# Forward pass: gated linear recurrence, MLPs, attention and a three-branch block

A Trainium2 kernel in raw Bass, and a series of changes to it. Each change is traced through the code, then its result is given.

The kernel records instructions into one list per engine (`PE`, `A`, `V`, `G`, `SP`) and plays each list in its recorded order; each call names tokens of earlier instructions, and `wanted` turns them into semaphore waits. `Stream` loads weight chunks into five `RAW` slots, and `high` and `low` split a weight into two float32r parts, except for the names in `WHOLE`, whose matmuls read `RAW` directly. In the first block, `xr_mm` products go through PSUM banks of `MAIN`, are scaled by the RMS factor in `RS`, pass a four-tap convolution into `XC`, and feed the block matmuls, sigmoid gates, `decay` and `scan`. `XG` shares its bytes with `GL`, and `TH` shares its bytes with `XRP`, so the tokens in `ct`, `xth` and `xtl` also protect reuse. The `rate` list computes the per-channel constants `cneg` and `cpos` in `SMALL`, which the Exp in `decay` and the Tanh in `block_gates` read as per-partition scales.

## The inputs

The reference program's inputs, by name, type and shape:

~~~text
x: float32 [1, 256, 1024]
norm_mix_g: float32 [2, 1024]
norm_mlp_g: float32 [2, 1024]
final_norm_g: float32 [1024]
rec_w_in: float32 [1, 1024, 2048]
rec_conv_w: float32 [1, 4, 1024]
rec_conv_b: float32 [1, 1024]
rec_w_a: float32 [1, 4, 256, 256]
rec_b_a: float32 [1, 1024]
rec_w_x: float32 [1, 4, 256, 256]
rec_b_x: float32 [1, 1024]
rec_lambda: float32 [1, 1024]
rec_w_out: float32 [1, 1024, 1024]
att_w_in: float32 [1, 1024, 1736]
att_kv_norm_g: float32 [1, 128]
att_w_uk: float32 [1, 16, 64, 128]
att_w_uv: float32 [1, 16, 128, 64]
att_w_o: float32 [1, 1024, 1024]
rel_bias: float32 [32, 16]
mlp_w_up: float32 [2, 1024, 4096]
mlp_w_down: float32 [2, 4096, 1024]
c_2: float32 [1, 1024]
ctx_2: float32 [1, 256, 1024]
c_ctx_2: float32 [1024]
norm_g_2: float32 [1, 1024]
w_ada_2: float32 [1, 1024, 3072]
b_ada_2: float32 [1, 3072]
w_in_2: float32 [1, 1024, 8704]
q_norm_g_2: float32 [1, 64]
k_norm_g_2: float32 [1, 64]
rpb_2: float32 [1, 8, 15, 31]
conv_short_w_2: float32 [1, 3, 512]
conv_conf_w_2: float32 [1, 31, 512]
conv_conf_b_2: float32 [1, 512]
ln_conf_g_2: float32 [1, 512]
ln_conf_b_2: float32 [1, 512]
w_out_a_2: float32 [1, 512, 1024]
w_out_b_2: float32 [1, 512, 1024]
w_out_c_2: float32 [1, 512, 1024]
w_o_2: float32 [1, 1024, 1024]
~~~

## The kernel

This version passes the check below. Parts that the changes do not touch are left out, as marked.

~~~python
import math
import numpy as np
import concourse.bass as bass
from concourse import mybir
ACT = mybir.ActivationFunctionType
ALU = mybir.AluOpType
AX = mybir.AxisListType
F32 = mybir.dt.float32
F32R = mybir.dt.float32r
D = 1024
T = 256
EPS = 1e-6
FF = 4096
NEG = -1e30
NRAW = 5
NW = 6
AHEAD_H = 5
AHEAD_L = 4
XR_WHOLE = range(8)
VEC_COLS = (
    ("mix0", 8), ("mlp0", 8), ("mix1", 8), ("mlp1", 8), ("fin", 8),
    ("conv_w", 32), ("conv_b", 8), ("b_a", 8), ("b_x", 8), ("lam", 8),
    ("kvg", 1), ("g2", 8), ("b_ada", 24), ("qg", 1), ("kg", 1),
    ("short_w", 12), ("conf_w", 124), ("conf_b", 4), ("ln_g", 4), ("ln_b", 4),
)
CON_COLS = (("ident", 128), ("causal", 384), ("window", 64), ("sel", 2),
            ("i1024", 2), ("i128", 2), ("i512", 2), ("bucket", 384))
KEPT = 584
def columns(cols):
    at, n = {}, 0
    for name, c in cols:
        at[name] = (n, n + c)
        n += c
    return at, n
class Engine:
    def __init__(self, sem):
        self.sem, self.n, self.ops, self.known = sem, 0, [], {}
    def __call__(self, fn, *after, inc=True):
        waits = wanted(after, self.known)
        for sem, value, seen in waits:
            for s, v in seen.items():
                if self.known.get(s, 0) < v:
                    self.known[s] = v
        self.ops.append(([(s, v) for s, v, _ in waits], fn, inc))
        if not inc:
            return None
# ... lines 47 to 50 left out
    def play(self, engine):
        for waits, fn, inc in self.ops:
            for sem, value in waits:
                engine.wait_ge(sem, value)
            ins = fn(engine)
            if inc:
                ins.then_inc(self.sem, 1)
def wanted(after, known):
    best = {}
    todo = list(after)
    while todo:
        tok = todo.pop()
        if tok is None:
            continue
# ... lines 65 to 75 left out
class Ring:
    def __init__(self, items):
        self.items, self.i = [x if isinstance(x, Buf) else Buf(x) for x in items], -1
    def next(self):
        for _ in self.items:
            self.i = (self.i + 1) % len(self.items)
            b = self.items[self.i]
            if not b.busy:
                b.busy = True
                return b
        raise AssertionError("every buffer is in use")
    def held(self):
        return all(b.busy for b in self.items)
class Buf:
    def __init__(self, t):
        self.t, self.free, self.busy = t, (), False
    def done(self, *toks):
        self.free, self.busy = toks, False
# ... lines 94 to 96 left out
):
    semaphores = []
    def sem(name):
        semaphores.append(nc.alloc_semaphore(name))
        return semaphores[-1]
    PE, A, V, G = (Engine(sem(n)) for n in ("s_pe", "s_act", "s_dve", "s_pool"))
    SP = Engine(sem("s_sp"))
    VC, NVEC = columns(VEC_COLS)
    CC, NCON = columns(CON_COLS)
    top = [16512]
    END = 229344
    def place(name, shape, dt=F32, at=None):
        size = 4
        for s in shape[1:]:
            size *= s
        size = (size + 31) // 32 * 32
        if at is None:
            off = top[0]
            top[0] += size
        else:
            off = at[0]
            at[0] += size
        assert off + size <= END, (name, off + size - END)
        return nc.alloc_sbuf_tensor_at(name, list(shape), dt, offset=off)
    CON = place("sb_con", [128, KEPT])
    assert CC["bucket"][0] == KEPT
    VEC = place("sb_vec", [128, NVEC])
    RAW = [place(f"raw{i}", [128, 2048]) for i in range(NRAW)]
    WH = [place(f"wh{i}", [128, 1024], F32R) for i in range(NW)]
    WL = [place(f"wl{i}", [128, 1024], F32R) for i in range(NW)]
    X = place("x", [128, 8, 256])
    XH = place("xh", [128, 8, 256], F32R)
    XL = place("xl", [128, 8, 256], F32R)
    RS = place("rs", [128, 256])
    SQA = place("sqa", [128, 256])
    SQB = [place(f"sqb{i}", [128, 256]) for i in range(2)]
    SQX = place("sqx", [128, 256])
    TMP = Ring([place(f"tmp{i}", [128, 256]) for i in range(4)])
    NEGH = place("negh", [128, 32])
    TINY = place("tiny", [128, 64])
    ADA = place("ada", [128, 24])
    ADC = place("adc", [128, 16])
    SMALL = place("small", [128, 128])
    GX, GC, G0, LNH = (place(n, [128, 8]) for n in ("gx", "gc", "g0", "lnh"))
    HALF = top[0]
    top[0] += 16384
    ARENA = top[0]
    def vc(name, i=0, n=1):
        lo = VC[name][0] + i
        return VEC[:, lo:lo + n]
    def cc(name):
        return CON[:, CC[name][0]:CC[name][1]]
    ident = cc("ident")
    PSUM = [nc.alloc_psum_tensor(f"ps{i}", [128, 512], F32) for i in range(6)]
    PAIR = nc.alloc_psum_tensor("ps67", [128, 1024], F32)
    MAIN = Ring(PSUM[0:4])
    AUX = [Buf(p) for p in PSUM[4:6] + [PAIR[:, 0:512], PAIR[:, 512:1024]]]
    def act(out, in_, func, *after, scale=1.0, bias=0.0, accum=None):
        return A(lambda e: e.activation(out, in_, func, bias=bias, scale=scale, accum_out=accum), *after)
    def copy(out, in_, *after, scale=1.0):
        return A(lambda e: e.activation(out, in_, ACT.Copy, scale=scale), *after)
    def tt(out, a, b, op, *after, eng=V):
        return eng(lambda e: e.tensor_tensor(out, a, b, op=op), *after)
    def ts(out, a, s1, op0, *after, s2=None, op1=None, eng=V):
        if op1 is None:
            return eng(lambda e: e.tensor_scalar(out, a, s1, None, op0=op0), *after)
        return eng(lambda e: e.tensor_scalar(out, a, s1, s2, op0=op0, op1=op1), *after)
    def stt(out, a, s, b, op0, op1, *after, accum=None):
        return V(lambda e: e.scalar_tensor_tensor(out, a, s, b, op0=op0, op1=op1, accum_out=accum), *after)
    def mm(out, lhsT, rhs, *after, start=True, stop=True, inc=None):
        return PE(lambda e: e.matmul(out, lhsT, rhs, start=start, stop=stop), *after,
                  inc=stop if inc is None else inc)
    def transpose(out, in_, *after, inc=True):
        return PE(lambda e: e.matmul(out, in_, ident, is_transpose=True), *after, inc=inc)
    def f32(ap):
        return ap.bitcast(F32)
    dma_n = {}
    def dma(out, in_, s, *after, eng=SP):
        eng(lambda e: e.dma_start(out, in_).then_inc(s, 16), *after, inc=False)
        dma_n[s] = dma_n.get(s, 0) + 16
        return (s, dma_n[s], {**eng.known, s: dma_n[s]})
# ... lines 178 to 180 left out
    def pair(names, w, k0, c0, cols=256, nk=8):
        src = w[k0:k0 + nk * 128, c0:c0 + cols].rearrange("(k p) c -> p k c", p=128)
        n = nk * cols
        ci = len(chunks)
        chunks.append(([(slice(0, n), nk, src)], len(names)))
        for j, name in enumerate(names):
            def view(raw, j=j):
                return raw[:, 0:n].rearrange("p (k c) -> p k c", k=nk)[:, :, j * 128:(j + 1) * 128]
            uses.append((name, ci, view))
    def plan():
        for j in range(2):
            pair([f"xr{j}"], rec_w_in, 0, 1024 + j * 128, cols=128)
        for j in (5, 6, 7):
            pair([f"xr{2 * j - 8}", f"xr{2 * j - 7}"], rec_w_in, 0, j * 256)
        for j in range(4):
            pair([f"gate{2 * j}", f"gate{2 * j + 1}"], rec_w_in, 0, j * 256)
# ... lines 197 to 203 left out
        for j in range(2):
            src = w_in2[:, 1024 + j * 256:1280 + j * 256].rearrange("(k p) c -> p k c", p=128)
            chunks.append(([(slice(0, 2048), 8, src)], 2))
            for u in range(2):
                uses.append((f"v2.{j}.{u}", len(chunks) - 1, lambda raw, u=u: raw[:, u * 1024:(u + 1) * 1024]
                             .rearrange("p (k c) -> p k c", k=4)))
        for j in range(2):
# ... lines 211 to 220 left out
        for i, w in ((1, w_out_b), (0, w_out_a), (2, w_out_c)):
            for j in range(4):
                pair([f"m{i}.{2 * j}", f"m{i}.{2 * j + 1}"], w_in2, 0, 5632 + i * 1024 + j * 256)
                src = w[:, j * 256:(j + 1) * 256].rearrange("(k p) c -> p k c", p=128)
                chunks.append(([(slice(0, 1024), 4, src)], 1))
                uses.append((f"out{i}.{j}", len(chunks) - 1,
                             lambda raw: raw[:, 0:1024].rearrange("p (k c) -> p k c", k=4)))
        for j in range(4):
            pair([f"fo{2 * j}", f"fo{2 * j + 1}"], w_o2, 0, j * 256)
    def plan_mlp(l):
        for j in range(16):
            pair([f"up{l}.{2 * j}", f"up{l}.{2 * j + 1}"], mlp_up[l], 0, j * 256)
        for j in range(4):
            for k in range(4):
                pair([f"dn{l}.{2 * j}.{k}", f"dn{l}.{2 * j + 1}.{k}"], mlp_down[l], k * 1024, j * 256)
    def plan_att():
        src = att_w_in[:, 1536:1736].rearrange("(k p) c -> p k c", p=128)
        ci = len(chunks)
        chunks.append(([(slice(0, 1600), 8, src)], 2))
        def view(raw, lo, hi):
            return raw[:, 0:1600].rearrange("p (k c) -> p k c", k=8)[:, :, lo:hi]
        uses.append(("qi3", ci, lambda raw: view(raw, 0, 128)))
        uses.append(("kw", ci, lambda raw: view(raw, 128, 200)))
        pair(["c", "qi0"], att_w_in, 0, 1024)
        pair(["qi1", "qi2"], att_w_in, 0, 1280)
        ci = len(chunks)
        chunks.append(([(slice(0, 2048), 2, att_kv.rearrange("p (c k) -> p c k", c=2))], 2))
        for j, name in enumerate(("uk", "uv")):
            uses.append((name, ci, lambda raw, j=j: raw[:, j * 1024:(j + 1) * 1024].rearrange(
                "p (k c) -> p k c", k=8)))
        for j in range(4):
# ... lines 252 to 255 left out
    WHOLE = {f"xr{f}" for f in XR_WHOLE}
    split = [u for u in uses if u[0] not in WHOLE]
    whole = [u for u in uses if u[0] in WHOLE]
    class Stream:
        def __init__(self):
            self.loaded, self.highs, self.lows, self.taken = 0, 0, 0, 0
            self.tok = [None] * len(chunks)
            self.left = [c[1] for c in chunks]
            self.readers = [[] for _ in chunks]
            self.w = Ring(list(zip(WH, WL)))
            self.tiles = {}
        def load(self, limit=None):
            while self.loaded < (len(chunks) if limit is None else limit):
                c = self.loaded
                prev = c - NRAW
                if prev >= 0 and self.left[prev]:
                    return
                after = self.readers[prev] if prev >= 0 else ()
                s = s_raw[c % NRAW]
                for sl, nk, src in chunks[c][0]:
                    dst = RAW[c % NRAW][:, sl].rearrange("p (k c) -> p k c", k=nk)
                    self.tok[c] = dma(dst, src, s, after)
                self.loaded += 1
        def used(self, c, *toks):
            self.readers[c].extend(toks)
            self.left[c] -= 1
            self.load()
        def high(self):
            name, c, view = split[self.highs]
            assert c < self.loaded
            b = self.w.next()
            b.raw = view(RAW[c % NRAW])
            nk, cols = b.raw.shape[1], b.raw.shape[2]
            b.H, b.L = (x[:, 0:nk * cols].rearrange("p (k c) -> p k c", k=nk) for x in b.t)
            b.th = copy(b.H, b.raw, self.tok[c], b.free)
            self.tiles[self.highs] = b
            self.highs += 1
        def low(self):
            b = self.tiles[self.lows]
            b.tl = tt(b.L, b.raw, f32(b.H), ALU.subtract, b.th, b.free)
            self.used(split[self.lows][1], b.th, b.tl)
            self.lows += 1
        def take(self, name):
            i = self.taken
            assert split[i][0] == name, (split[i][0], name)
            ahead_h = min(AHEAD_H, 1 + i // 2)
            ahead_l = min(AHEAD_L, ahead_h)
            while self.highs < min(i + ahead_h + 1, len(split)):
                if self.highs > i and self.w.held():
                    break
                self.high()
                if self.lows < min(i + ahead_l + 1, self.highs - 1):
                    self.low()
            while self.lows < min(i + ahead_l + 1, self.highs):
                self.low()
            self.taken += 1
            return self.tiles.pop(i)
        def take_whole(self, name):
            n, c, view = whole.pop(0)
            assert n == name, (n, name)
            return view(RAW[c % NRAW]), self.tok[c], c
    s_in = sem("s_in")
    s_con = sem("s_con")
    s_x = [sem(f"s_x{i}") for i in range(4)]
    xv = xT.rearrange("(t p) n -> p t n", p=128)
    ws = Stream()
    ws.load(1)
    t_in = dma(VEC[:], vec[:], s_in)
    t_x = [dma(X[:, 2 * i:2 * i + 2], xv[:, 2 * i:2 * i + 2], s_x[i]) for i in range(4)]
    ws.load(2)
    t_con = dma(CON[:], con[:, 0:KEPT], s_con)
    ws.load(4)
    RIW = place("riw", [128, 4, 2, 2, 256], at=[HALF])
    s_ri = [sem(f"s_ri{n}") for n in range(4)]
    t_ri = []
    for n in range(4):
        for m, w in enumerate((rec_w_a, rec_w_x)):
            t = dma(RIW[:, n, m], w[n].rearrange("(j p) i -> p j i", p=128), s_ri[n])
        t_ri.append(t)
        if n == 1:
            ws.load(5)
    ws.load()
    t_negh = G(lambda e: e.memset(NEGH[:], -0.5))
    def tile_mm(out, w, xh, xl, xth, xtl, order=range(8), free=(), start=True, stop=True, keep=False, first=0):
        n = len(order)
        tok = None
        for i, k in enumerate(order):
            wi = first + i
            mm(out, w.H[:, wi], xh[:, k], w.th, xth[k], free, start=start and i == 0, stop=False)
# ... lines 345 to 350 left out
    VAR, RST = TINY[:, 0:2], TINY[:, 2:4]
    class Rms:
        def __init__(self, squared=False, dst=None):
            self.t_acc, self.t_last, self.phase, self.squared, self.dst = None, None, 0, squared, dst
            self.tok = self.tok2 = None
        def add(self, t, src, tok):
            if t == 0:
                self.t_acc = act(SQA[:], src, ACT.Square, tok, state["sqa"])
                return
            b = SQB[t % 2]
            ts_ = act(b[:], src, ACT.Square, tok, state["sqb"][t % 2])
            if t < 7:
                self.t_acc = tt(SQA[:], SQA[:], b[:], ALU.add, ts_, self.t_acc)
                state["sqb"][t % 2] = self.t_acc
            else:
                self.t_last = ts_
        def step(self):
            self.phase += 1
            if self.phase == 1:
                p = AUX[0]
                inv = cc("i1024")
                for b in range(2):
                    o = p.t[:, 2 * b:2 * b + 2]
                    mm(o, SQA[:, b * 128:(b + 1) * 128], inv, self.t_acc, t_con, p.free, start=True, stop=False)
                    tok = mm(o, SQB[1][:, b * 128:(b + 1) * 128], inv, self.t_last, start=False, stop=True)
                state["sqa"] = tok
                state["sqb"][1] = tok
                tv = ts(VAR, p.t[:, 0:4:2], EPS, ALU.add, tok, state["tiny"])
                p.done(tv)
                self.t_rst = tt(RST, VAR, NEGH[:, 0:2], ALU.pow, tv, t_negh, state["rstok"], eng=G)
                state["tiny"] = self.t_rst
            elif self.phase == 2:
                p = AUX[1]
                for b in range(2):
                    tok = mm(p.t[:, b * 128:(b + 1) * 128], RST[:, b:b + 1].to_broadcast([128, 128]), ident,
                             self.t_rst, p.free, t_con)
                state["rstok"] = tok
                if self.squared:
                    self.tok2 = act(RS[:], p.t[:, 0:256], ACT.Square, tok, state["rs"])
                    p.done(self.tok2)
                elif self.dst is not None:
                    self.tok = copy(self.dst[:], p.t[:, 0:256], tok)
                    p.done(self.tok)
                else:
                    self.tok = copy(RS[:], p.t[:, 0:256], tok, state["rs"])
                    p.done(self.tok)
        @property
        def ready(self):
            return self.phase >= 2
    xth, xtl = [None] * 8, [None] * 8
    xt = [t_x[t // 2] for t in range(8)]
    x_free = [()]
    def scale_split(t, gain):
        xth[t] = copy(XH[:, t], X[:, t], xt[t], x_free[0], t_in, scale=gain)
        xtl[t] = stt(XL[:, t], X[:, t], gain, f32(XH[:, t]), ALU.mult, ALU.subtract, xth[t], x_free[0])
    def add_to_x(t, src, tok, rms, gain):
        xt[t] = tt(X[:, t], X[:, t], src, ALU.add, tok, xt[t], xth[t], xtl[t])
        scale_split(t, gain)
        rms.add(t, X[:, t], xt[t])
        return xt[t]
    s_out = sem("s_out")
    ov = outT.rearrange("(t p) n -> p t n", p=128)
    def out_tile(t):
        dma(ov[:, t], X[:, t], s_out, xt[t])
    def run(n, mmf, evac, rms, need_rs=True):
        pend = []
        for i in range(n):
            pend.append((i, mmf(i)))
            if rms and not rms.ready:
                rms.step()
            if not need_rs or rms is None or rms.ready:
                for p in pend:
                    evac(*p)
                pend = []
        assert not pend
    at = [ARENA]
    XRP = place("xrp", [128, 8, 260], at=at)
    XC = place("xc", [128, 8, 256], at=at)
    YH = place("yh", [128, 8, 256], F32R, at=at)
    YL = place("yl", [128, 8, 256], F32R, at=at)
    GL = place("gl", [128, 8, 256], at=at)
    RR = place("rr", [128, 8, 256], at=at)
    II = place("ii", [128, 8, 256], at=at)
    XG = GL
    TH = XRP[:, :, 0:256]
    t_pad = G(lambda e: e.memset(XRP[:, :, 0:3], 0.0))
    rms = Rms()
    xgt = [None] * 8
    for t in range(8):
        xgt[t] = ts(XG[:, t], X[:, t], vc("mix0", t), ALU.mult, t_x[t // 2], t_in)
    for t in range(8):
        rms.add(t, X[:, t], xt[t])
    def xg_split(t):
        xth[t] = copy(XH[:, t], XG[:, t], xgt[t])
        xtl[t] = tt(XL[:, t], XG[:, t], f32(XH[:, t]), ALU.subtract, xth[t])
    S = [SMALL[:, 8 * i:8 * i + 8] for i in range(11)]
    lam = vc("lam", 0, 8)
    cneg, cpos, t_c = S[9], S[10], None
    rate = [
        lambda q: stt(S[0], lam, -1.0, lam, ALU.mult, ALU.max, t_in),
        lambda q: act(S[1], S[0], ACT.Exp, q, scale=-1.0),
        lambda q: ts(S[2], S[1], 2.0, ALU.add, q),
        lambda q: V(lambda e: e.reciprocal(S[3], S[2]), q),
        lambda q: tt(S[4], S[1], S[3], ALU.mult, q),
        lambda q: tt(S[5], S[4], S[4], ALU.mult, q),
        lambda q: ts(S[6], S[5], 1.0 / 13, ALU.mult, q),
    ] + [
        lambda q, n=n: stt(S[6], S[6], 1.0 / n, S[5], ALU.add, ALU.mult, q) for n in (11, 9, 7, 5, 3)
    ] + [
        lambda q: stt(S[6], S[6], 1.0, S[4], ALU.add, ALU.mult, q),
        lambda q: ts(S[7], lam, -1.0, ALU.mult, q, s2=0.0, op1=ALU.max),
        lambda q: stt(S[8], S[6], 2.0, S[7], ALU.mult, ALU.add, q),
        lambda q: ts(S[9], S[8], -8.0, ALU.mult, q),
        lambda q: ts(S[10], S[8], 8.0, ALU.mult, q),
    ]
    for part in rate:
        t_c = part(t_c)
    ct = [None] * 8
    def xr_mm(f, between=None):
        b = MAIN.next()
        o = b.t[:, 0:256]
        if f in XR_WHOLE:
            w, tw, c = ws.take_whole(f"xr{f}")
            for k in range(8):
                if k == 4 and between:
                    between()
                tok = mm(o, w[:, k], XG[:, k], tw, xgt[k], b.free, start=k == 0, stop=k == 7)
            ws.used(c, tok)
            return b, tok
        w = ws.take(f"xr{f}")
        if between:
            tile_mm(o, w, XH, XL, xth, xtl, order=range(4), free=b.free, stop=False, keep=True)
            between()
            return b, tile_mm(o, w, XH, XL, xth, xtl, order=range(4, 8), start=False, first=4)
        return b, tile_mm(o, w, XH, XL, xth, xtl, free=b.free)
    t_xr = [None] * 8
    def xr_evac(f, bt):
        b, tok = bt
        q = tt(XRP[:, f, 3:259], b.t[:, 0:256], RS[:], ALU.mult, tok, rms.tok)
        b.done(q)
        state["rs"] = q
        t_xr[f] = q, act(XC[:, f], XRP[:, f, 0:256], ACT.Identity, q, t_pad, scale=vc("conv_w", f), bias=vc("conv_b", f))
    def taps(f):
        q = t_xr[f]
        for k in range(1, 4):
            q = stt(XC[:, f], XRP[:, f, k:k + 256], vc("conv_w", 8 * k + f), XC[:, f], ALU.mult, ALU.add, q)
        ct[f] = q
    gt = [None] * 8
    gate_bank = {}
    def gate_mm(f):
        w, b = ws.take(f"gate{f}"), MAIN.next()
        tok = tile_mm(b.t[:, 0:256], w, XH, XL, xth, xtl, free=b.free)
        if f == 7:
            x_free[0] = tok
        gate_bank[f] = b, tok
    def gate_evac(f):
        b, tok = gate_bank.pop(f)
        q = tt(GL[:, f], b.t[:, 0:256], RS[:], ALU.mult, tok)
        b.done(q)
        state["rs"] = q
        gt[f] = q
    it, rt, thk, xct = [None] * 8, [None] * 8, [None] * 8, [None] * 8
    ri_banks = Ring([AUX[2], AUX[3], AUX[0], AUX[1]])
    ri_bank = {}
    def block_mm(n):
        for t in (2 * n, 2 * n + 1):
            for m in range(2):
                b = ri_banks.next()
                for j in range(2):
                    k = 2 * n + j
                    tok = mm(b.t[:, 0:256], RIW[:, n, m, j, 128 * (t % 2):128 * (t % 2) + 128], XC[:, k], t_ri[n],
                             ct[k], b.free, start=j == 0, stop=j == 1)
                ri_bank[t, m] = b, tok
        xct[2 * n] = xct[2 * n + 1] = tok
    def block_gates(n):
        for t in (2 * n, 2 * n + 1):
            for m, (dst, bias) in enumerate(((RR, "b_a"), (II, "b_x"))):
                b, tok = ri_bank.pop((t, m))
                q = act(dst[:, t], b.t[:, 0:256], ACT.Sigmoid, tok, bias=vc(bias, t))
                b.done(q)
                (rt, it)[m][t] = q
        for t in (2 * n, 2 * n + 1):
            thk[t] = act(TH[:, t], RR[:, t], ACT.Tanh, rt[t], t_c, ct[t], scale=cpos[:, t:t + 1])
    def input_gate(n):
        for t in (2 * n, 2 * n + 1):
            it[t] = tt(II[:, t], II[:, t], XC[:, t], ALU.mult, it[t], ct[t])
    q_a, q_v, q_s = {}, {}, {}
    yth, ytl = [None] * 8, [None] * 8
    def decay(tiles):
        def squared(t):
            b = TMP.next()
            q = act(b.t[:], RR[:, t], ACT.Square, q_a[t], b.free)
            q_v[t] = stt(TH[:, t], b.t[:], 1.0, TH[:, t], ALU.add, ALU.mult, q, thk[t])
            b.done(q_v[t])
        for n, t in enumerate(tiles):
            q_a[t] = act(RR[:, t], RR[:, t], ACT.Exp, thk[t], scale=cneg[:, t:t + 1])
            if n:
                squared(tiles[n - 1])
        squared(tiles[-1])
    def scan(tiles):
        def run_(t):
            q_s[t] = V(lambda e: e.tensor_tensor_scan(XC[:, t], RR[:, t], II[:, t], 0.0, op0=ALU.mult, op1=ALU.add),
                       q_u[t], q_a[t], it[t], xct[t])
        for n, t in enumerate(tiles):
            q = act(TH[:, t], TH[:, t], ACT.Sqrt, q_v[t])
            q_u[t] = tt(II[:, t], II[:, t], TH[:, t], ALU.mult, q, it[t])
            if n:
                run_(tiles[n - 1])
        run_(tiles[-1])
    def gelu(t):
        q_g[t] = act(GL[:, t], GL[:, t], ACT.Gelu_apprx_tanh, gt[t])
    def gated(tiles):
        def low_part(t):
            ytl[t] = tt(YL[:, t], GL[:, t], f32(YH[:, t]), ALU.subtract, yth[t])
        for n, t in enumerate(tiles):
            q = tt(GL[:, t], XC[:, t], GL[:, t], ALU.mult, q_s[t], q_g[t])
            yth[t] = copy(YH[:, t], GL[:, t], q)
            if n:
                low_part(tiles[n - 1])
        low_part(tiles[-1])
    q_u, q_g = {}, {}
    xr = [xr_mm(0)]
    rms.step()
    xr.append(xr_mm(1, rms.step))
    xr.append(xr_mm(2))
    xr_evac(0, xr[0])
    xr.append(xr_mm(3))
    for f in range(8):
        if f < 7:
            xr_evac(f + 1, xr[f + 1])
        taps(f)
        if f < 4:
            xg_split(2 * f)
            xg_split(2 * f + 1)
        if f % 2:
            block_mm(f // 2)
        if f in (2, 4, 6):
            block_gates(f // 2 - 1)
        if f in (3, 5, 7):
            input_gate(f // 2 - 1)
        if f < 4:
            xr.append(xr_mm(f + 4))
        if f == 5:
            gate_mm(0)
        if f in (2, 3, 4):
            ws.high()
            ws.low()
    gate_mm(1)
    gate_evac(0)
    block_gates(3)
    input_gate(3)
    decay(range(8))
    gate_mm(2)
    gate_evac(1)
    gate_mm(3)
    scan(range(8))
    gate_evac(2)
    gate_mm(4)
    gate_evac(3)
    for t in range(4):
        gelu(t)
    gate_mm(5)
    gate_evac(4)
    gated((0, 1, 2, 3))
    gate_mm(6)
    gate_evac(5)
    gelu(4)
    gelu(5)
    gate_mm(7)
    gated((4, 5))
    gate_evac(6)
    gate_evac(7)
    gelu(6)
    gelu(7)
    gated((6, 7))
    at = [HALF]
    CB = place("cb", [128, 2, 1024], at=at)
    at_a = at[0]
    EB = place("eb", [16, 384], at=at)
    RB = place("rb", [32, 16], at=at)
    BUCKET = place("bucket", [32, 384], at=at)
    e_dram = nc.dram_tensor("e_scratch", (16, 128, 256), F32, kind="Internal").ap()
    s_e, s_cb = sem("s_e"), sem("s_cb")
    dma(RB[:], rel_bias[:], s_in, xct)
    t_rb = dma(BUCKET[:], con[0:32, KEPT:NCON], s_in, xct)
    t_cb = dma(CB[:].rearrange("p a b -> p (a b)"), bass.AP(cond.tensor, 0, [[0, 128], [1, 2048]]), s_cb, xct)
    rms = Rms(squared=True)
    def ro_mm(f):
        w, b = ws.take(f"ro{f}"), MAIN.next()
        n = 0
        for k in range(8):
# ... lines 642 to 647 left out
    def ro_evac(f, bt):
        b, tok = bt
        b.done(add_to_x(f, b.t[:, 0:256], tok, rms, vc("mlp0", f)))
    run(8, ro_mm, ro_evac, None)
    q = mm(AUX[2].t[0:16, 0:384], RB[:], BUCKET[:], t_rb, AUX[2].free)
# ... lines 653 to 656 left out
    def mlp(l, rms, finish):
        at = [ARENA]
        HH = place(f"hh{l}", [128, 32, 256], F32R, at=at)
        HL = place(f"hl{l}", [128, 32, 256], F32R, at=at)
        hth, htl = [None] * 32, [None] * 32
        last = [None]
        def up_mm(f):
            w, b = ws.take(f"up{l}.{f}"), MAIN.next()
            last[0] = tile_mm(b.t[:, 0:256], w, XH, XL, xth, xtl, free=b.free)
            return b, last[0]
        def up_evac(f, bt):
            b, tok = bt
            r, s = TMP.next(), TMP.next()
            q = act(r.t[:], b.t[:, 0:256], ACT.Relu, tok, r.free)
            b.done(q)
            hth[f] = act(HH[:, f], r.t[:], ACT.Square, q)
            sq = act(s.t[:], r.t[:], ACT.Square, q, s.free)
            r.done(hth[f], sq)
            htl[f] = tt(HL[:, f], s.t[:], f32(HH[:, f]), ALU.subtract, sq, hth[f])
# ... lines 676 to 678 left out
            if l == 1:
                context(f)
        run(32, up_mm, up_evac, rms, need_rs=False)
        x_free[0] = last[0]
        for j in range(4):
            bs = [MAIN.next(), MAIN.next()]
            for k in range(4):
                for i in range(2):
                    w = ws.take(f"dn{l}.{2 * j + i}.{k}")
                    b = bs[i]
                    tok = tile_mm(b.t[:, 0:256], w, HH, HL, hth, htl, order=range(8 * k, 8 * k + 8),
                                  free=b.free, start=k == 0, stop=k == 3)
                    if k == 3:
                        m = TMP.next()
                        q = tt(m.t[:], b.t[:, 0:256], RS[:], ALU.mult, tok, rms.tok2, m.free)
                        b.done(q)
                        state["rs"] = q
# ... lines 696 to 698 left out
    def attention(rms, rms_next):
        at = [ARENA]
        QI = place("qi", [128, 4, 256], at=at)
        KI = place("ki", [128, 256], at=at)
        WT = place("wt", [128, 256], at=at)
        s_ki = sem("s_ki")
        RT = Ring([place(f"rt{i}", [128, 384], at=at) for i in range(2)])
        at2 = [ARENA]
        SX = Ring([place(f"sx{i}", [128, 384], at=at2) for i in range(3)])
        PT = Ring([place(f"pt{i}", [128, 384], at=at2) for i in range(2)])
        at = [max(at[0], at2[0])]
        SC = place("score", [128, 384], at=at)
        MK = place("mask", [128, 384], at=at)
        C = place("c", [128, 256], at=at)
        CSQ = place("csq", [128, 256], at=at)
        CH = place("ch", [128, 256], F32R, at=at)
        CL = place("cl", [128, 256], F32R, at=at)
        KK = place("kk", [128, 8, 256], at=at)
        VV = place("vv", [128, 2, 1024], at=at)
        at_q = at[0]
        Q = place("q", [128, 8, 256], at=at)
        BM = Ring([place(f"bm{i}", [128, 384], at=at) for i in range(2)])
        OS = Ring([place(f"os{i}", [128, 2, 128], at=at) for i in range(2)])
        OH = place("oh", [128, 8, 256], F32R, at=[at_q])
        OL = place("ol", [128, 8, 256], F32R, at=at)
        BT = place("bt", [128, 16, 256], at=[HALF])
        RQ, CVAR, CRS = TINY[:, 4:6], TINY[:, 6:8], TINY[:, 8:10]
        WI = SMALL[:, 0:16]
        M8 = [SMALL[:, 16 + 8 * i:24 + 8 * i] for i in range(2)]
        MN, SM, RC = (SMALL[:, 32 + 32 * i:64 + 32 * i] for i in range(3))
# ... lines 729 to 733 left out
        def product(name):
            w, b = ws.take(name), MAIN.next()
            tok = tile_mm(b.t[:, 0:256], w, XH, XL, xth, xtl, free=b.free)
            return b, tok
        def qi_evac(j, bt):
            b, tok = bt
            qit[j] = copy(QI[:, j], b.t[:, 0:256], tok)
            b.done(qit[j])
        def kw_mm():
            w, b = ws.take("kw"), MAIN.next()
            return b, tile_mm(b.t[0:72, 0:256], w, XH, XL, xth, xtl, free=b.free)
        def kw_evac(bt):
            b, tok = bt
            q = tt(KI[0:64, :], b.t[0:64, 0:256], RS[0:64, :], ALU.mult, tok, rms.tok)
            kit[0] = (q, dma(KI[64:128, :], KI[0:64, :], s_ki, q, eng=A))
            q = copy(WT[64:72, :], b.t[64:72, 0:256], tok)
            b.done(kit[0][0], q)
            return q
# ... lines 752 to 764 left out
        def c_evac(bt):
            b, tok = bt
            q = tt(C[:], b.t[:, 0:256], RS[:], ALU.mult, tok)
            b.done(q)
            return act(CSQ[:], C[:], ACT.Square, q)
        def c_norm1(tok):
            p = AUX[0]
            for blk in range(2):
                q = mm(p.t[:, 2 * blk:2 * blk + 2], CSQ[:, blk * 128:blk * 128 + 128], cc("i128"), tok, p.free)
            q = ts(CVAR, p.t[:, 0:4:2], EPS, ALU.add, q)
            p.done(q)
            return tt(CRS, CVAR, NEGH[:, 0:2], ALU.pow, q, eng=G)
# ... lines 777 to 861 left out
        def q_tile(m):
            b, tok = product(f"q{m}")
            qt[m] = tt(Q[:, m], b.t[:, 0:256], RS[:], ALU.mult, tok)
            b.done(qt[m])
            state["rs"] = qt[m]
            if m == 7:
                x_free[0] = tok
        LB = Ring(AUX[0:2])
        TB, OB = AUX[2], AUX[3]
# ... lines 871 to 894 left out
        def flip(h):
            u = unit[h]
            for i in range(3):
                tok = transpose(TB.t[:, i * 128:(i + 1) * 128], u["s"].t[:, i * 128:(i + 1) * 128], u["exp"], TB.free)
            u["s"].done(tok)
            u["p"] = PT.next()
            u["pt"] = copy(u["p"].t[:], TB.t[:, 0:384], tok, u["p"].free)
            TB.done(u["pt"])
# ... lines 903 to 918 left out
        def outputs(m):
# ... lines 920 to 925 left out
            TB.done(otl[m])
        def step(k):
            if k < 16:
                logits(k)
            if 0 <= k - 1 < 16:
                flip(k - 1)
            if 0 <= k - 2 < 16:
                values(k - 2)
            if k >= 4 and k % 2 == 0:
                outputs((k - 4) // 2)
# ... lines 936 to 948 left out
    HCH = place("hch", [128, 8, 256], F32R, at=[HALF])
    HCL = place("hcl", [128, 8, 256], F32R, at=[HALF + 8192])
    CTX = place("ctx", [128, 8, 256], at=[HALF + 8192])
# ... lines 952 to 971 left out
    class Final:
        def __init__(self):
            self.acc, self.last, self.phase = [None, None], [None, None], 0
        def finish(self, t, src, tok):
# ... lines 976 to 987 left out
            return xt[t]
        def step(self):
            self.phase += 1
            if self.phase == 1:
                p = AUX[0]
                for i, acc in enumerate((SQA, SQX)):
                    for b in range(2):
                        o = p.t[:, 4 * i + 2 * b:4 * i + 2 * b + 2]
                        sl = slice(b * 128, b * 128 + 128)
                        mm(o, acc[:, sl], cc("i1024"), self.acc[i], p.free, start=True, stop=False)
                        tok = mm(o, self.last[i][0].t[:, sl], cc("i1024"), self.last[i][1], start=False)
                for b, _ in self.last:
                    b.done(tok)
                q = ts(TINY[:, 16:18], p.t[:, 0:4:2], EPS, ALU.add, tok)
                q = stt(TINY[:, 18:20], TINY[:, 16:18], EPS, p.t[:, 4:8:2], ALU.mult, ALU.add, q)
                p.done(q)
                self.t_pow = tt(TINY[:, 20:24], TINY[:, 16:20], NEGH[:, 0:4], ALU.pow, q, eng=G)
            elif self.phase == 2:
                p = AUX[1]
                for b in range(4):
                    tok = mm(p.t[:, b * 128:(b + 1) * 128], TINY[:, 20 + b:21 + b].to_broadcast([128, 128]), ident,
                             self.t_pow, p.free)
                self.tok = copy(SQX[:], p.t[:, 256:512], tok)
                self.tok1 = copy(RS[:], p.t[:, 0:256], tok, state["rs"])
                p.done(self.tok1)
    def block2(final, context):
        at = [HALF]
        SA = place("sa", [128, 4, 256], at=at)
        SCZ = place("scz", [128, 4, 256], at=at)
        YBL = place("ybl", [128, 4, 256], F32R, at=at)
        at_m = at[0]
        CGT = place("cgt", [128, 2, 256], at=at)
        BY = place("by", [128, 2, 256], at=at)
        at[0] = max(at[0], HALF + 16384)
        CV = place("cv", [128, 4, 258], at=at)
        MACC = place("macc", [128, 8, 256], at=[at_m])
        at_kv = at[0]
        K, KC = (place(n, [128, 4, 256], at=at) for n in ("k2", "kc2"))
        VL, VX = (place(n, [128, 2, 512], at=at) for n in ("v2", "vc2"))
        at2 = [at_kv]
        MH, ML = (place(n, [128, 8, 256], F32R, at=at2) for n in ("mh", "ml"))
        at_q = at[0]
        Q = place("q2", [128, 4, 256], at=at)
        YAH = place("yah", [128, 4, 256], F32R, at=[at_q])
        YAL = place("yal", [128, 4, 256], F32R, at=at)
        YBH = place("ybh", [128, 4, 256], F32R, at=at)
        at_u = at[0]
        UP = place("up2", [128, 4, 286], at=at)
        YCH = place("ych", [128, 4, 256], F32R, at=[at_u])
        at_c = at[0]
        CA = place("ca", [128, 4, 256], at=at)
        YCL = place("ycl", [128, 4, 256], F32R, at=[at_c])
        NB = place("nb", [128, 8 * 384 + 256], at=at)
        at_s = at[0]
        S = Ring([place(f"s2{i}", [128, 512], at=at) for i in range(2)])
        PT = Ring([place(f"pt2{i}", [128, 512], at=at) for i in range(2)])
        RE = place("re", [128, 16, 64], at=[at_s])
        OS = Ring([place(f"os2{i}", [128, 2, 128], at=at) for i in range(2)])
        RSL = SQB[0]
        T2 = Ring(TMP.items + [Buf(place("t2", [128, 256], at=at)), Buf(SQB[1])])
        T2.items[5].free = state["sqb"]
        HV, HR = SMALL[:, 0:16], SMALL[:, 16:32]
        QG = SMALL[:, 32:33]
        MN, SM, RC = (SMALL[:, 40 + 16 * i:56 + 16 * i] for i in range(3))
        LV, LR = TINY[:, 24:26], TINY[:, 26:28]
        class HeadNorm:
            def __init__(self, dst, gain, p, free=()):
                self.dst, self.gain, self.p, self.free = dst, gain, p, free
                self.sq, self.raw, self.tok = [None] * 4, [None] * 4, [None] * 4
            def add(self, f, b, tok):
                o = b.t[:, 0:256]
                self.raw[f] = copy(self.dst[:, f], o, tok, self.free)
                s = T2.next()
                q = act(s.t[:], o, ACT.Square, tok, s.free)
                b.done(q)
                self.sq[f] = (s, q)
            def sums(self, f):
                s, q = self.sq[f]
                for b in range(2):
                    self.t_sum = mm(self.p.t[:, 4 * f + 2 * b:4 * f + 2 * b + 2], s.t[:, b * 128:b * 128 + 128],
                                    cc("sel"), q, self.p.free)
                s.done(self.t_sum)
            def scale(self):
                q = ts(HV, self.p.t[:, 0:16], EPS, ALU.add, self.t_sum, hn["v"])
                self.p.done(q)
                hn["v"] = q = tt(HR, HV, NEGH[:, 0:16], ALU.pow, q, hn["r"], eng=G)
                hn["r"] = self.t_re = V(lambda e: e.tensor_copy(
                    RE[:], HR.unsqueeze(2).to_broadcast([128, 16, 64])), q, hn["re"])
# ... lines 1076 to 1090 left out
        def product(name, xh=XH, xl=XL, th=xth, tl=xtl, w=None, keep=False):
            w = w or ws.take(name)
            b = MAIN.next()
            return b, tile_mm(b.t[:, 0:256], w, xh, xl, th, tl, free=b.free, keep=keep)
# ... lines 1095 to 1159 left out
        def window_bias(h):
            nb = NB[:, h * 384:(h + 1) * 384].rearrange("p (u c) -> p u c", u=6)
            nbt[h] = stt(nb, nb, -1.0, cc("window").unsqueeze(1).to_broadcast([128, 6, 64]), ALU.mult, ALU.add, t_nb, t_con)
        LB = Ring(AUX[0:2])
        TB, OB = AUX[2], AUX[3]
# ... lines 1165 to 1167 left out
        def prenorm(n):
            xt[n] = stt(X[:, n], X[:, n], vc("fin", n), RS[:], ALU.mult, ALU.mult, final.tok1, xt[n], xth[n], xtl[n])
# ... lines 1170 to 1236 left out
        CONV = (3, 0, 3, 3, 4)
        taps = [(t, j) for pr in (0, 2) for j in range(31) for t in (pr, pr + 1)]
        def convolve(n):
            for _ in range(min(n, len(taps))):
# ... lines 1241 to 1247 left out
                else:
                    cat[t] = stt(CA[:, t], UP[:, t, j:j + 256], w, CA[:, t], ALU.mult, ALU.add, cat[t])
        def twice_sigmoid_times(dst, zb, ztok, other, *after):
            t = T2.next()
            q = act(t.t[:], zb.t[:, 0:256], ACT.Tanh, ztok, t.free, scale=0.5)
            q = stt(dst, t.t[:], 1.0, other, ALU.add, ALU.mult, q, *after)
            t.done(q)
            return q
# ... lines 1256 to 1427 left out
    w_dram = nc.dram_tensor("w_scratch", (120, 64, 64), F32, kind="Internal").ap()
# ... lines 1429 to 1432 left out
    AW = Ring([place(f"aw{i}", [128, 1024], at=at) for i in range(2)])
    s_aw = [sem(f"s_aw{i}") for i in range(2)]
    ada_bufs, ada_toks = [], {"junk": AUX[2].free, "next": 0}
    def ada_load():
        n = ada_toks["next"]
        ada_toks["next"] += 1
        b = AW.next()
        b.load = dma(b.t[:], w_adaT[n * 128:(n + 1) * 128, :], s_aw[n % 2], b.free, t_e)
        ada_bufs.append(b)
# ... lines 1442 to 1488 left out
        def _(e):
            SP.play(e)
            e.wait_ge(s_out, dma_n[s_out])
        @block.tensor
        def _(e):
            PE.play(e)
        @block.scalar
        def _(e):
            A.play(e)
        @block.vector
        def _(e):
            V.play(e)
        @block.gpsimd
        def _(e):
            G.play(e)
def t5_bucket(dist):
    n = np.maximum(dist, 0)
    nf = np.maximum(n, 1).astype(np.float32)
    large = 16 + (np.log(nf / np.float32(16)) / np.float32(math.log(8.0)) * np.float32(16)).astype(np.int32)
    return np.where(n < 16, n, np.minimum(large, 31))
# ... lines 1509 to 1511 left out
    def put(name, a):
        con[:a.shape[0], CC[name][0]:CC[name][1]] = a
# ... lines 1514 to 1529 left out
    def cols(a):
        return a.reshape(-1, 128).T
    def twice(a):
        return np.concatenate([a, a]).reshape(128, 1)
    def taps(a):
        return np.concatenate([cols(r) for r in a], 1)
# ... lines 1536 to 1556 left out
def kernel(**inputs):
# ... lines 1558 to 1561 left out
    for name, a in layout(inputs).items():
        a = np.ascontiguousarray(a)
        arrays[f"in_{name}_dram"] = a
        args.append(nc.dram_tensor(f"in_{name}_dram", a.shape, mybir.dt.from_np(a.dtype), kind="ExternalInput").ap())
    args.append(nc.dram_tensor("out_0_dram", (1024, 256), F32, kind="ExternalOutput").ap())
# ... lines 1567 to 1570 left out
~~~

## The check

Each version is built for the chip and then run in the instruction-level simulator with its race detector on. The run must end, and the outputs must be finite and agree with the reference within bounds. A version can fail by a data race (a PSUM bank conflict among them), a semaphore race, a deadlock, NaN or inf, wrong values, a read of memory that it has not written, or a refusal by the build. The simulator fills memory that was never written with NaN and refuses most reads of bytes that still belong to an earlier tile.

## Change 1, to the kernel above

~~~diff
--- before.py
+++ after.py
@@ -16,7 +16,7 @@
 NW = 6
 AHEAD_H = 5
 AHEAD_L = 4
-XR_WHOLE = range(8)
+XR_WHOLE = (0, 1, 4, 5, 6, 7)
 VEC_COLS = (
     ("mix0", 8), ("mlp0", 8), ("mix1", 8), ("mlp1", 8), ("fin", 8),
     ("conv_w", 32), ("conv_b", 8), ("b_a", 8), ("b_x", 8), ("lam", 8),
@@ -438,14 +438,13 @@
     xgt = [None] * 8
     for t in range(8):
         xgt[t] = ts(XG[:, t], X[:, t], vc("mix0", t), ALU.mult, t_x[t // 2], t_in)
+        rms.add(t, X[:, t], xt[t])
     for t in range(8):
-        rms.add(t, X[:, t], xt[t])
-    def xg_split(t):
         xth[t] = copy(XH[:, t], XG[:, t], xgt[t])
         xtl[t] = tt(XL[:, t], XG[:, t], f32(XH[:, t]), ALU.subtract, xth[t])
     S = [SMALL[:, 8 * i:8 * i + 8] for i in range(11)]
     lam = vc("lam", 0, 8)
-    cneg, cpos, t_c = S[9], S[10], None
+    cneg, cpos, t_c = S[9], S[10], [None]
     rate = [
         lambda q: stt(S[0], lam, -1.0, lam, ALU.mult, ALU.max, t_in),
         lambda q: act(S[1], S[0], ACT.Exp, q, scale=-1.0),
@@ -463,8 +462,9 @@
         lambda q: ts(S[9], S[8], -8.0, ALU.mult, q),
         lambda q: ts(S[10], S[8], 8.0, ALU.mult, q),
     ]
-    for part in rate:
-        t_c = part(t_c)
+    def decay_rate(n=1):
+        for _ in range(min(n, len(rate))):
+            t_c[0] = rate.pop(0)(t_c[0])
     ct = [None] * 8
     def xr_mm(f, between=None):
         b = MAIN.next()
@@ -494,6 +494,7 @@
         q = t_xr[f]
         for k in range(1, 4):
             q = stt(XC[:, f], XRP[:, f, k:k + 256], vc("conv_w", 8 * k + f), XC[:, f], ALU.mult, ALU.add, q)
+            decay_rate(2)
         ct[f] = q
     gt = [None] * 8
     gate_bank = {}
@@ -511,8 +512,7 @@
         gt[f] = q
     it, rt, thk, xct = [None] * 8, [None] * 8, [None] * 8, [None] * 8
     ri_banks = Ring([AUX[2], AUX[3], AUX[0], AUX[1]])
-    ri_bank = {}
-    def block_mm(n):
+    def block_gates(n):
         for t in (2 * n, 2 * n + 1):
             for m in range(2):
                 b = ri_banks.next()
@@ -520,17 +520,16 @@
                     k = 2 * n + j
                     tok = mm(b.t[:, 0:256], RIW[:, n, m, j, 128 * (t % 2):128 * (t % 2) + 128], XC[:, k], t_ri[n],
                              ct[k], b.free, start=j == 0, stop=j == 1)
-                ri_bank[t, m] = b, tok
-        xct[2 * n] = xct[2 * n + 1] = tok
-    def block_gates(n):
-        for t in (2 * n, 2 * n + 1):
-            for m, (dst, bias) in enumerate(((RR, "b_a"), (II, "b_x"))):
-                b, tok = ri_bank.pop((t, m))
+                dst, bias = (RR, "b_a") if m == 0 else (II, "b_x")
                 q = act(dst[:, t], b.t[:, 0:256], ACT.Sigmoid, tok, bias=vc(bias, t))
                 b.done(q)
-                (rt, it)[m][t] = q
+                if m == 0:
+                    rt[t] = q
+                else:
+                    it[t] = q
+        xct[2 * n] = xct[2 * n + 1] = tok
         for t in (2 * n, 2 * n + 1):
-            thk[t] = act(TH[:, t], RR[:, t], ACT.Tanh, rt[t], t_c, ct[t], scale=cpos[:, t:t + 1])
+            thk[t] = act(TH[:, t], RR[:, t], ACT.Tanh, rt[t], t_c[0], ct[t], scale=cpos[:, t:t + 1])
     def input_gate(n):
         for t in (2 * n, 2 * n + 1):
             it[t] = tt(II[:, t], II[:, t], XC[:, t], ALU.mult, it[t], ct[t])
@@ -569,10 +568,9 @@
                 low_part(tiles[n - 1])
         low_part(tiles[-1])
     q_u, q_g = {}, {}
-    xr = [xr_mm(0)]
+    xr = [xr_mm(0), xr_mm(1)]
     rms.step()
-    xr.append(xr_mm(1, rms.step))
-    xr.append(xr_mm(2))
+    xr.append(xr_mm(2, rms.step))
     xr_evac(0, xr[0])
     xr.append(xr_mm(3))
     for f in range(8):
@@ -580,24 +578,16 @@
             xr_evac(f + 1, xr[f + 1])
         taps(f)
         if f < 4:
-            xg_split(2 * f)
-            xg_split(2 * f + 1)
-        if f % 2:
-            block_mm(f // 2)
-        if f in (2, 4, 6):
-            block_gates(f // 2 - 1)
-        if f in (3, 5, 7):
-            input_gate(f // 2 - 1)
-        if f < 4:
             xr.append(xr_mm(f + 4))
+        if f in (2, 4, 6, 7):
+            block_gates(max(f - 2, 0) // 2 if f < 7 else 3)
+        if f in (4, 6):
+            input_gate(f // 2 - 2)
         if f == 5:
             gate_mm(0)
-        if f in (2, 3, 4):
-            ws.high()
-            ws.low()
+    gate_evac(0)
+    input_gate(2)
     gate_mm(1)
-    gate_evac(0)
-    block_gates(3)
     input_gate(3)
     decay(range(8))
     gate_mm(2)
~~~

The change moves xr2 and xr3 to split weights, splits all XG tiles during setup, issues the rate list from taps through decay_rate, merges block_mm into block_gates, and reorders the surrounding calls. Two things are to be checked: whether the rate list is fully issued before the first block_gates call uses cpos and t_c[0], and whether each block_gates call follows the taps of both its XC tiles.

`taps` issues three `stt` steps and calls `decay_rate(2)` after each, six entries per tile. The seventeen entries of `rate` go as six in `taps(0)`, six in `taps(1)` and five in `taps(2)`. The first `block_gates` call is at `f` = 2, after `taps(2)`, so `t_c[0]` is then the token of the last entry, the write of `S[10]`. The Tanh waits for it. `S[9]` is the entry before, and the write of `S[10]` waits on its token, so `decay`, whose Exp waits for `thk[t]`, finds `cneg` written too.

The index expression gives blocks 0, 1, 2 and 3 at `f` 2, 4, 6 and 7. They read tiles up to 1, 3, 5 and 7, and `taps(f)` runs earlier in the same iteration, so both `ct` entries are tokens each time. `xct` is set before `scan(range(8))`.

`xr_mm(2)` and `xr_mm(3)` now read `XH` and `XL`; the setup loop has set all eight `xth` and `xtl`, and `tile_mm` passes `xth[k]`. Every token names an earlier recorded instruction, so the waits form no circle.

Verdict: it passes the check.

Result: the version passed the check.

## Change 2, to the kernel above

~~~diff
--- before.py
+++ after.py
@@ -579,9 +579,7 @@
         if f < 7:
             xr_evac(f + 1, xr[f + 1])
         taps(f)
-        if f < 4:
-            xg_split(2 * f)
-            xg_split(2 * f + 1)
+        xg_split(f)
         if f % 2:
             block_mm(f // 2)
         if f in (2, 4, 6):
~~~

The change calls xg_split once per iteration for tile f, over all eight iterations, instead of twice per iteration over the first four. Two things are to be checked: whether all eight tiles of XH and XL are written, with xth and xtl set, when gate_mm(0) is issued, and whether every xg_split read of XG finishes before gate_evac writes the same bytes through GL.

`xg_split(f)` now sets `xth[f]` and `xtl[f]` in iteration `f`, so tiles 6 and 7 are split at `f` 6 and 7. `gate_mm(0)` is still issued under `if f == 5`. At that point `xth` holds six tokens and two `None` entries, and `tile_mm` walks `order=range(8)`.

Its matmul for `k` = 6 is `mm(out, w.H[:, wi], xh[:, k], w.th, xth[k], free, ...)` with `xth[6]` equal to `None`, which `wanted` skips. The copy that writes `XH[:, 6]` is appended to `A` one iteration later. No wait recorded in `gate_mm(0)` can reach an increment that had not been recorded, and that copy waits only for `xgt[6]`. The read on `PE` and the write on `A` have no order between them, so this is a data race on `XH`; tile 7 has the same gap, one step of `k` further on.

The alias is safe for the tile concerned: `gate_evac(0)` writes only `GL[:, 0]`, after the token of `gate_mm(0)`, whose matmuls waited for `xth[0]` and follow the `xr` matmuls on `PE`. The kernel fails at the unguarded read of tile 6.

Verdict: it fails with a data race.

Result: the version failed with a data race.

~~~text
RaceCondition: Single-core race (core 0)
READ(xh_69) without proper synchronization with prior op WRITE(xh_69) which is Activation instruction #40, but this READ is only synchronized with Activation instructions through #38.
Prior Instruction I-8047 : ACT Activation out=[dt.float32r@xh_69_set+1536:[[2048, 128], [1, 256]]] in=[dt.float32@gl_94_set+1536:[[2048, 128], [1, 256]], 0, 1, 0] func=ActivationFunctionType.Copy  update:S[s_act]++1
Current Instruction I-691 :  PE Matmult out=[dt.float32@ps0_set:[[512, 128], [1, 256]]] in=[dt.float32r@xh_69_set+1536:[[2048, 128], [1, 256]], dt.float32r@wh0_56_set+768:[[1024, 128], [1, 128]]] start_tensor_calc=False stop_tensor_calc=False tile_size=(128, 128) tile_position=(0, 0) 
~~~

## Change 3, on top of change 1

~~~diff
--- before.py
+++ after.py
@@ -322,7 +322,7 @@
     ws.load(1)
     t_in = dma(VEC[:], vec[:], s_in)
     t_x = [dma(X[:, 2 * i:2 * i + 2], xv[:, 2 * i:2 * i + 2], s_x[i]) for i in range(4)]
-    ws.load(2)
+    ws.load(3)
     t_con = dma(CON[:], con[:, 0:KEPT], s_con)
     ws.load(4)
     RIW = place("riw", [128, 4, 2, 2, 256], at=[HALF])
@@ -529,7 +529,7 @@
                     it[t] = q
         xct[2 * n] = xct[2 * n + 1] = tok
         for t in (2 * n, 2 * n + 1):
-            thk[t] = act(TH[:, t], RR[:, t], ACT.Tanh, rt[t], t_c[0], ct[t], scale=cpos[:, t:t + 1])
+            thk[t] = act(TH[:, t], RR[:, t], ACT.Tanh, rt[t], t_c, ct[t], scale=cpos[:, t:t + 1])
     def input_gate(n):
         for t in (2 * n, 2 * n + 1):
             it[t] = tt(II[:, t], II[:, t], XC[:, t], ALU.mult, it[t], ct[t])
~~~

The change loads a third weight chunk before CON and passes the list t_c, instead of its element t_c[0], among the tokens of the Tanh activation in block_gates. Two things are to be checked: whether wanted resolves the list t_c to the token of the write of cpos when the activation is recorded, and whether the chunk brought forward by ws.load(3) lands in a free RAW slot.

`t_c` is the list `[None]`, and `decay_rate` replaces its single element. `act` hands its tokens on as `*after`, and `waits = wanted(after, self.known)` runs when the activation is recorded, so the element read is the current one. A list is an argument already in use: `load` passes `self.readers[prev]` to `dma`, and for chunk 0, used once by `xr0`, that is a list of exactly one token. In the checked kernel that list is what orders the reload of `RAW[0]` behind its matmuls, so `wanted` resolves such a list to its token.

At `f` = 2 `taps(0)`, `taps(1)` and `taps(2)` have issued six, six and five entries, all seventeen. The element is then the token of the write of `S[10]`, and the Tanh of `block_gates(0)` waits for `cpos`. The later blocks find the same element.

`ws.load(3)` issues chunk 2 into `RAW[2]` with `prev` equal to -3, so the slot is fresh. Chunks 3 and 4 take the two remaining slots, and chunk 5 waits for `left[0]`. `high` for `xr2` waits for `self.tok[2]`, and `t_con` keeps its own semaphore `s_con`.

Verdict: it passes the check.

Result: the version passed the check.

## Change 4, on top of change 1

~~~diff
--- before.py
+++ after.py
@@ -16,7 +16,7 @@
 NW = 6
 AHEAD_H = 5
 AHEAD_L = 4
-XR_WHOLE = (0, 1, 4, 5, 6, 7)
+XR_WHOLE = range(8)
 VEC_COLS = (
     ("mix0", 8), ("mlp0", 8), ("mix1", 8), ("mlp1", 8), ("fin", 8),
     ("conv_w", 32), ("conv_b", 8), ("b_a", 8), ("b_x", 8), ("lam", 8),
@@ -322,7 +322,7 @@
     ws.load(1)
     t_in = dma(VEC[:], vec[:], s_in)
     t_x = [dma(X[:, 2 * i:2 * i + 2], xv[:, 2 * i:2 * i + 2], s_x[i]) for i in range(4)]
-    ws.load(2)
+    ws.load(3)
     t_con = dma(CON[:], con[:, 0:KEPT], s_con)
     ws.load(4)
     RIW = place("riw", [128, 4, 2, 2, 256], at=[HALF])
@@ -439,7 +439,7 @@
     for t in range(8):
         xgt[t] = ts(XG[:, t], X[:, t], vc("mix0", t), ALU.mult, t_x[t // 2], t_in)
         rms.add(t, X[:, t], xt[t])
-    for t in range(8):
+    def xg_split(t):
         xth[t] = copy(XH[:, t], XG[:, t], xgt[t])
         xtl[t] = tt(XL[:, t], XG[:, t], f32(XH[:, t]), ALU.subtract, xth[t])
     S = [SMALL[:, 8 * i:8 * i + 8] for i in range(11)]
@@ -577,23 +577,29 @@
         if f < 7:
             xr_evac(f + 1, xr[f + 1])
         taps(f)
+        xg_split(f)
+        if f in (1, 2):
+            block_gates(f - 1)
         if f < 4:
             xr.append(xr_mm(f + 4))
-        if f in (2, 4, 6, 7):
-            block_gates(max(f - 2, 0) // 2 if f < 7 else 3)
-        if f in (4, 6):
-            input_gate(f // 2 - 2)
-        if f == 5:
-            gate_mm(0)
+        if f in (3, 4):
+            input_gate(f - 3)
+        if f == 4:
+            decay(range(4))
+        if f == 6:
+            scan(range(4))
+    gate_mm(0)
+    block_gates(2)
     gate_evac(0)
     input_gate(2)
+    block_gates(3)
     gate_mm(1)
     input_gate(3)
-    decay(range(8))
+    decay(range(4, 8))
     gate_mm(2)
     gate_evac(1)
     gate_mm(3)
-    scan(range(8))
+    scan(range(4, 8))
     gate_evac(2)
     gate_mm(4)
     gate_evac(3)
~~~

The change returns all xr products to whole weights, loads a third chunk before CON, splits one XG tile per iteration, moves block_gates and input_gate, and runs decay and scan in halves. Two things are to be checked: whether decay_rate has issued the write of cpos before block_gates(0) reads it, and whether ct[2] and ct[3] are both set when block_gates(1) is issued.

`decay_rate(2)` is called three times in each `taps`, so `taps(0)` and `taps(1)` issue twelve of the seventeen entries of `rate`. `block_gates(0)` now comes at `f` = 1, directly after `xg_split(1)`. At that point `t_c[0]` is the token of the twelfth entry, the `n` = 3 step into `S[6]`. `S[7]`, `S[8]`, `S[9]` and `S[10]` are still in the list.

The Tanh of `block_gates(0)` reads `cpos`, which is `S[10]`, and waits for `rt[t]`, that twelfth entry and `ct[t]`. The write of `S[10]` is recorded on `V` later, in `taps(2)`; its own wait is for the write of `S[9]`, not for the Tanh. `A` may read the column before, during or after the write, so this is a data race on `SMALL`, and on the chip the scale could be stale bytes.

`ct[2]` is set by `taps(2)`, but `ct[3]` is `None` when `block_gates(1)` is issued at `f` = 2, which leaves its read of `XC[:, 3]` unordered against the Identity in `xr_evac(3)`. That Identity stands behind the Tanh on `A`, so the first conflict is the one on `cpos`.

Verdict: it fails with a data race.

Result: the version failed with a data race.

~~~text
RaceCondition: Single-core race (core 0)
READ(small_84) without proper synchronization with prior op WRITE(small_84) which is DVE instruction #46, but this READ is only synchronized with DVE instructions through #36.
Prior Instruction I-9641 : DVE TensorScalarPtr wait:S[s_dve]>=44 out=[dt.float32@small_84_set+80:[[128, 128], [1, 8]]] in=[dt.float32@small_84_set+64:[[128, 128], [1, 8]], 8] op0=AluOpType.mult reverse0=False op1=AluOpType.bypass reverse1=False apply_transpose=False is_tensor_scalar_addr=False is_scalar_tensor_tensor=False is_tensor_tensor_scan=False negate_second_output=False  update:S[s_dve]++1
[cut]
~~~
